# Four-layer transformer forward pass with attention, gated convolution and feed-forward blocks

A Trainium2 kernel in Tile, and a series of changes to it. Each change is traced through the code, then its result is given.

The kernel keeps the 256-token residual `h` transposed in SBUF and runs four layers, each an `nsa`, `moba` or `conv` mixer followed by `ffn`, then a final norm and store. Weights arrive as one stream of 128 × 128 tiles, eight to a part; `take` walks the stream by `self.pos` and splits the current part and up to four ahead of it into a float32r high part (`whi`) and the remainder (`wlo`), except that "F" parts stay whole in float32. TensorE sums high·high, high·low and low·high products in PSUM banks of the tags "A", "B" and "C", while the Scalar, Vector and GpSimd engines split operands, scale, normalise and form softmax. The root-mean-square factor is applied after a projection, or before it for the products of `ffn` from `f` 7 on, from sums that `rms_sums` forms during the first projection of each block; the final norm has no projection. Semaphores and slots come from the tile accesses: a new tile of a tag waits until every access to an earlier tile in its slot is done.

## The inputs

The reference program's inputs, by name, type and shape:

~~~text
x: float32 [1, 256, 1024]
norm_mix: float32 [4, 1024]
norm_ffn: float32 [4, 1024]
norm_final: float32 [1024]
ffn_w_gate: float32 [4, 1024, 2816]
ffn_w_up: float32 [4, 1024, 2816]
ffn_w_down: float32 [4, 2816, 1024]
nsa_w_in: float32 [2, 1024, 2608]
nsa_w_out: float32 [2, 1024, 1024]
nsa_cmp_pos_k: float32 [2, 32, 64]
nsa_cmp_pos_v: float32 [2, 32, 64]
nsa_cmp_k_w1: float32 [2, 2048, 256]
nsa_cmp_k_w2: float32 [2, 256, 64]
nsa_cmp_v_w1: float32 [2, 2048, 256]
nsa_cmp_v_w2: float32 [2, 256, 64]
moba_w_in: float32 [1, 1024, 3072]
moba_w_out: float32 [1, 1024, 1024]
conv_w_in: float32 [1, 1024, 3072]
conv_w: float32 [1, 3, 1024]
conv_w_out: float32 [1, 1024, 1024]
~~~

## The kernel

This version passes the check below.

~~~python
from contextlib import ExitStack
import numpy as np
import concourse.bass as bass
import concourse.tile as tile
from concourse import mybir
from concourse.masks import make_identity
F32 = mybir.dt.float32
F32R = mybir.dt.float32r
AF = mybir.ActivationFunctionType
OP = mybir.AluOpType
AX = mybir.AxisListType
PSUM = bass.MemoryType.PSUM
P = 128
D = 1024
S = 256
KT = D // P
NT = S // P
DFF = 2816
FT = DFF // P
DH = 64
EPS = 1e-6
QSCALE = 0.125
NEG = -3.0e38
PART = 8
LAYERS = range(4)
AHEAD = 5
RAW_BUFS = 4
W_BUFS = 5
PR_BUFS = 4
FF_BUFS = 24
ROW_BUFS = 7
PT_BUFS = 5
PS_BUFS = {"A": 4, "B": 3, "C": 1}
NSA_ORDER = ("A K0 q K3 F q F K1 F q F E G K2 q C c0 s D q s T t0 V q s T P q P s T P q T s "
             "c1 s P T t1 s P T s P T P T P").split()
MOBA_ORDER = ("V0 k k V1 q q k k s s q q T s k q s P T k T P q s P T q q P T k s T k s P s P T T P P").split()
LO = {"V": "vp", "q": "vp", "nsa_out": "p", "moba_out": "vvvp", "G": "vvp", "K": "vp", "A": "vp", "moba_q": "p", "moba_V": "vp", "moba_k": "vvvp"}
HI = {"q": "aav", "A": "aav", "G": "aav", "K": "av", "nsa_out": "a", "moba_out": "v", "moba_k": "avv", "moba_V": "aav", "moba_q": "avv", "V": "a"}
OUT_BANKS = "AAAB"
CMP_BANK = "B"
GELU = "vector"
CONE = "vector"
NPAIR = 8
NCMP = 15
TANH_C = 0.7978845608028654
class Kernel:
    def __init__(self, ctx, tc, ap):
        self.tc, self.nc, self.ap = tc, tc.nc, ap
        self.const = ctx.enter_context(tc.tile_pool(name="const", bufs=1))
        self.wp = ctx.enter_context(tc.tile_pool(name="wp", bufs=3))
        self.work = ctx.enter_context(tc.tile_pool(name="work", bufs=2))
        self.ps = ctx.enter_context(tc.tile_pool(name="ps", bufs=2, space=PSUM))
        self.pos = 0
        self.raw = {}
        self.parts = {}
        self.nblk = ap["w"].shape[0]
        self.names = [step for step, name, _, c in stream()
                      for _ in range(len(c) // P * (FT if name == "ffn_w_down" else 4 if step == "F" else KT))][::PART]
        self.n = 0
    def uid(self, s):
        self.n += 1
        return f"{s}_{self.n}"
    def sb(self, shape, tag, dt=F32, bufs=2):
        return self.work.tile(shape, dt, tag=tag, name=self.uid(tag), bufs=bufs)
    def ff(self, shape, dt=F32R):
        return self.work.tile(shape, dt, tag="ff", name=self.uid("ff"), bufs=FF_BUFS)
    def row(self):
        return self.sb([P, S], "row", bufs=ROW_BUFS)
    def bank(self, tag):
        return self.ps.tile([P, 512], F32, tag=tag, name=self.uid("ps" + tag), bufs=PS_BUFS[tag])
    def load_part(self, q, cut=1):
        t = self.wp.tile([P, PART * P], F32, tag="raw", name=f"raw{q}", bufs=RAW_BUFS)
        n = PART * P // cut
        for i in range(cut):
            self.nc.sync.dma_start(t[:, i * n:(i + 1) * n], self.ap["w"][q, :, i * n:(i + 1) * n])
        self.raw[q] = t
    def split_part(self, q):
        nc = self.nc
        if self.names[q] == "F":
            t = self.wp.tile([P, PART * P], F32, tag="whi", name=f"wf{q}", bufs=W_BUFS)
            nc.sync.dma_start(t, self.ap["w"][q])
            self.parts[q] = (t, t)
            return
        if q not in self.raw:
            self.load_part(q)
        src = self.raw.pop(q)
        hi = self.wp.tile([P, PART * P], F32R, tag="whi", name=f"whi{q}", bufs=W_BUFS)
        lo = self.wp.tile([P, PART * P], F32R, tag="wlo", name=f"wlo{q}", bufs=W_BUFS)
        lo_eng, hi_eng = (e.get(self.names[q], d) for e, d in ((LO, "v"), (HI, "a")))
        eng = {"p": nc.gpsimd, "v": nc.vector}[lo_eng[q % len(lo_eng)]]
        copy = {"a": nc.scalar.copy, "v": nc.vector.tensor_copy}[hi_eng[q % len(hi_eng)]]
        n = PART * P // (2 if q < 4 else 1)
        for o in range(0, PART * P, n):
            c = slice(o, o + n)
            copy(hi[:, c], src[:, c])
            eng.tensor_tensor(out=lo[:, c], in0=src[:, c], in1=hi[:, c].bitcast(F32), op=OP.subtract)
        self.parts[q] = (hi, lo)
    def take(self, n=1):
        q, o = divmod(self.pos, PART)
        assert o + n <= PART
        for x in range(q, min(q + AHEAD, self.nblk)):
            if x not in self.parts:
                self.split_part(x)
        self.pos += n
        hi, lo = self.parts[q]
        return hi[:, o * P:(o + n) * P], lo[:, o * P:(o + n) * P]
    def mm3(self, out, wt, act, first, last):
        mm = self.nc.tensor.matmul
        mm(out, wt[0], act[0], start=first, stop=False)
        mm(out, wt[0], act[1], start=False, stop=False)
        mm(out, wt[1], act[0], start=False, stop=last)
    def group_wide(self, outs, acts):
        mm = self.nc.tensor.matmul
        m, n = len(outs), len(acts)
        todo = [(k, o) for k in range(n) for o in range(m)]
        while todo:
            size = min(PART - self.pos % PART, len(todo))
            run = [(k, o, self.take()) for k, o in todo[:size]]
            todo = todo[size:]
            if not todo and self.sums is None:
                self.rms_sums()
            def high(of):
                for k, o, w in of:
                    mm(outs[o], w[0], acts[k].rearrange("p i s -> p (i s)"), start=(k == 0), stop=(k == n - 1))
            high(x for x in run if x[0] < n - 1)
            for k, o, w in run:
                mm(outs[o][:, :S], w[1], acts[k][:, 0, :], start=False, stop=False)
            high(x for x in run if x[0] == n - 1)
    def group(self, outs, acts):
        n = len(acts)
        for k, a in enumerate(acts):
            if k == n - 1 and self.sums is None:
                self.rms_sums()
            for o in outs:
                self.mm3(o, self.take(), (a[:, 0, :], a[:, 1, :]), k == 0, k == n - 1)
    def split(self, dst, src):
        self.nc.scalar.copy(dst[:, 0], src)
        self.nc.vector.tensor_tensor(out=dst[:, 1], in0=src, in1=dst[:, 0].bitcast(F32), op=OP.subtract)
    def prep(self, k, norm):
        nc = self.nc
        h = self.h[k]
        g = self.gain[:, norm, k:k + 1]
        if k == 0:
            self.at = [None] * KT
            self.scaled_rows = []
            self.ssq = None
        if norm < 8:
            a = self.work.tile([P, 2, S], F32R, tag="at", name=self.uid("at"), bufs=8)
            nc.vector.tensor_scalar(a[:, 0, :], h, g, None, op0=OP.mult)
            nc.vector.scalar_tensor_tensor(a[:, 1, :], h, g, a[:, 0, :].bitcast(F32), op0=OP.mult, op1=OP.subtract)
            self.at[k] = a
        else:
            hg = self.row()
            nc.vector.tensor_scalar(hg, h, g, None, op0=OP.mult)
            self.scaled_rows.append(hg)
        if k == 0:
            self.ssq = self.sb([P, S], "ssq", bufs=1)
            nc.scalar.activation(self.ssq, h, AF.Square)
            return
        sq = self.row()
        nc.scalar.activation(sq, h, AF.Square)
        if k < KT - 1:
            nc.gpsimd.tensor_tensor(out=self.ssq, in0=self.ssq, in1=sq, op=OP.add)
        else:
            self.sq = sq
    def turn_rows(self, k):
        if k == 0:
            self.turned = [[self.bank(c) for _ in range(NT)] for c in "AB"]
        for t in range(NT):
            c = slice(k % 4 * P, (k % 4 + 1) * P)
            self.nc.tensor.transpose(self.turned[k // 4][t][:, c], self.scaled_rows[k][:, t * P:(t + 1) * P],
                                     self.ident)
    def rms_sums(self):
        nc = self.nc
        pt = self.sums = self.bank("C" if self.norm == 8 else "B")
        for t in range(NT):
            c = slice(t * P, (t + 1) * P)
            nc.tensor.matmul(pt[:, t:t + 1], self.ssq[:, c], self.ones, start=True, stop=False)
            nc.tensor.matmul(pt[:, t:t + 1], self.sq[:, c], self.ones, start=False, stop=True)
    def rms_tokens(self):
        nc = self.nc
        v = self.sb([P, NT], "var")
        nc.vector.tensor_scalar(v, self.sums[:, :NT], 1.0 / D, EPS, op0=OP.mult, op1=OP.add)
        self.rstd = self.sb([P, NT], "rstd")
        nc.gpsimd.tensor_tensor(out=self.rstd, in0=v, in1=self.mhalf, op=OP.pow)
    def rms_rows(self):
        nc = self.nc
        pb = self.bank("B")
        for t in range(NT):
            nc.tensor.transpose(pb[:, t * P:(t + 1) * P], self.rstd[:, t:t + 1].to_broadcast([P, P]), self.ident)
        self.rb = self.sb([P, S], "rb", bufs=1)
        nc.vector.tensor_copy(self.rb, pb[:, :S])
    def begin(self, norm):
        self.norm, self.sums, self.rstd, self.rb = norm, None, None, None
        self.late = []
        return self.at
    def project(self, puts, at):
        ps = [self.bank("AABB"[i])[:, :S] for i in range(len(puts))]
        self.group(ps, at)
        self.late += zip(puts, ps)
        if self.rstd is None:
            self.rms_tokens()
            return
        if self.rb is None:
            self.rms_rows()
        for put, p in self.late:
            put(p)
        self.late = []
    def out_proj(self, acts, norm):
        m = 0
        for n in (4, 1, 1, 1, 1):
            ps = [self.bank(OUT_BANKS[i]) for i in range(n)]
            self.group_wide(ps, acts)
            for i, p in enumerate(ps):
                h = self.h[m + i]
                self.nc.vector.tensor_tensor(out=h, in0=p[:, :S], in1=h, op=OP.add)
                self.nc.vector.tensor_tensor(out=h, in0=p[:, S:], in1=h, op=OP.add)
            for i in range(n):
                self.prep(m + i, norm)
            if norm == 8:
                for k in range(max(m - 4, 0), m + n - 4):
                    self.turn_rows(k)
            m += n
    def normed(self, k, norm):
        nc = self.nc
        if k % 2 == 0:
            self.pair = self.sb([P, 2, 2, S], "pt", F32R, bufs=PT_BUFS)
        a, x = self.pair[:, k % 2], self.row()
        nc.vector.scalar_tensor_tensor(x, self.h[k], self.gain[:, norm, k:k + 1], self.rb, op0=OP.mult, op1=OP.mult)
        self.split(a, x)
        return a
    def ffn(self, norm):
        nc = self.nc
        hs, at, final = [], self.begin(norm), []
        def half(dst, p, scale):
            nc.scalar.copy(dst, p[:, S:])
            nc.vector.tensor_tensor(out=dst, in0=p[:, :S], in1=dst, op=OP.add)
            if scale:
                nc.vector.tensor_tensor(out=dst, in0=dst, in1=self.rb, op=OP.mult)
        def act(pg, pu, scale):
            gu = self.sb([P, 2, S], "gu")
            sg, hf = self.row(), self.row()
            half(gu[:, 0, :], pg, scale)
            nc.scalar.activation(sg, gu[:, 0, :], AF.Silu)
            half(gu[:, 1, :], pu, scale)
            nc.vector.tensor_tensor(out=hf, in0=sg, in1=gu[:, 1, :], op=OP.mult)
            h2 = self.ff([P, 2, S])
            self.split(h2, hf)
            hs.append(h2)
        def products(f, a):
            p = [self.bank(c) for c in ("AA", "CB", "AA", "AA", "BB")[f - 2 if f < 4 else 2 + f % 3]]
            for o in p:
                self.group_wide([o], a)
            return p
        ps = [self.bank(c) for c in "AABB"]
        self.group_wide(ps, at)
        self.rms_tokens()
        p = products(2, at)
        self.rms_rows()
        for f in range(2):
            act(ps[2 * f], ps[2 * f + 1], True)
        for f in range(2, FT):
            late = f < 7
            if f > 2:
                p = products(f, at if late else final)
            act(*p, late)
            if len(final) < KT:
                final += [self.normed(len(final) + i, norm) for i in range(2)]
        self.out_proj(hs, norm + 1)
    def scaled(self, p):
        f = self.row()
        self.nc.vector.tensor_tensor(out=f, in0=p, in1=self.rb, op=OP.mult)
        return f
    def values(self, at, put):
        ws = [self.take(4) for _ in range(KT)]
        ps = [self.bank("A") for _ in range(NT)]
        mm = self.nc.tensor.matmul
        for k, a in enumerate(at):
            if k == KT - 1 and self.sums is None:
                self.rms_sums()
            for t, p in enumerate(ps):
                s = slice(t * P, (t + 1) * P)
                mm(p, a[:, 0, s], ws[k][0], start=(k == 0), stop=False)
                mm(p, a[:, 0, s], ws[k][1], start=False, stop=False)
                mm(p, a[:, 1, s], ws[k][0], start=False, stop=(k == KT - 1))
        if self.rstd is None:
            self.rms_tokens()
        for t, p in enumerate(ps):
            put(t, p)
    def softmax(self, cols, gates):
        nc = self.nc
        pr = self.sb([P, 3 * S], "pr", bufs=PR_BUFS)
        mn = self.sb([P, 4], "mn", bufs=3)
        den = self.sb([P, 4], "den", bufs=3)
        rc = self.sb([P, 4], "rc", bufs=3)
        for j, (src, c) in enumerate(cols):
            n = c.stop - c.start
            nc.vector.tensor_tensor_reduce(pr[:, c], src, self.mask[:, S - n:], -QSCALE, 3.0e38, OP.add, OP.min,
                                           mn[:, j:j + 1])
        for j, (src, c) in enumerate(cols):
            nc.scalar.activation(pr[:, c], pr[:, c], AF.Exp, bias=mn[:, j:j + 1],
                                 scale=-1.0, accum_out=den[:, j:j + 1])
        nc.vector.reciprocal(rc, den)
        for j, (src, c) in enumerate(cols):
            nc.gpsimd.tensor_scalar(pr[:, c], pr[:, c], rc[:, j:j + 1], gates[j], op0=OP.mult, op1=OP.mult)
        return pr
    def steps(self, order, does):
        n = {}
        for step in order:
            k = step[0]
            n[k] = int(step[1:]) if step[1:] else n.get(k, -1) + 1
            does[k](n[k])
    def put_keys(self, dst, p):
        nc = self.nc
        f = self.scaled(p)
        for i in range(2):
            r = slice(i * DH, (i + 1) * DH)
            nc.scalar.copy(dst[r, 0, i, :], f[r])
            nc.vector.tensor_tensor(out=dst[r, 1, i, :], in0=f[r], in1=dst[r, 0, i, :].bitcast(F32), op=OP.subtract)
    def pad_keys(self):
        for kt in self.keys:
            for a in range(2):
                self.nc.gpsimd.memset(kt[(1 - a) * DH:(2 - a) * DH, :, a, :].bitcast(F32), 0.0)
    def moba(self, norm):
        nc, at = self.nc, self.begin(norm)
        mm = nc.tensor.matmul
        v = [[], []]
        def put_values(t, p):
            r = self.rstd[:, t:t + 1]
            for c in range(2):
                x = self.ff([P, 2, S])
                src = p[:, c * S:(c + 1) * S]
                nc.scalar.activation(x[:, 0, :], src, AF.Identity, scale=r)
                nc.vector.scalar_tensor_tensor(x[:, 1, :], src, r, x[:, 0, :].bitcast(F32), op0=OP.mult,
                                               op1=OP.subtract)
                v[t].append(x)
        qs, outs, prs, pend = [], [], [], []
        def project_k(p):
            self.project([lambda x: self.put_keys(self.keys[p % 4], x)], at)
        def project_q(p):
            q = self.ff([P, 2, S])
            self.project([lambda x: self.split(q, self.scaled(x))], at)
            qs.append(q)
        def scores(p):
            q, kt = qs[p], self.keys[p % 4]
            s = []
            for t in range(NT):
                n = (t + 1) * P
                o = self.bank("A")[:, :2 * n].rearrange("p (a s) -> p a s", a=2)
                c = slice(t * P, (t + 1) * P)
                mm(o, q[:, 0, c], kt[:, 0, :, :n], start=True, stop=False)
                mm(o, q[:, 1, c], kt[:, 0, :, :n], start=False, stop=False)
                mm(o, q[:, 0, c], kt[:, 1, :, :n], start=False, stop=True)
                s.append(o)
            cols = [(s[t][:, i], slice((t + i) * S if t else i * P, (t + i + 1) * S if t else (i + 1) * P))
                    for t in range(NT) for i in range(2)]
            prs.append(self.softmax(cols, [1.0] * 4))
        def turn(p):
            pr = prs[p]
            b0, b1 = self.bank("B"), self.bank("B")
            for i in range(2):
                nc.tensor.transpose(b0[:, i * S:i * S + P], pr[:, i * P:(i + 1) * P], self.ident)
                o = (1 + i) * S
                nc.tensor.transpose(b0[:, i * S + P:(i + 1) * S], pr[:, o:o + P], self.ident)
                nc.tensor.transpose(b1[:, i * P:(i + 1) * P], pr[:, o + P:o + S], self.ident)
            t0 = self.sb([P, 2, 512], "pt", F32R, bufs=PT_BUFS)
            t1 = self.sb([P, 2, S], "pt", F32R, bufs=PT_BUFS)
            self.split(t0, b0)
            self.split(t1, b1[:, :S])
            pend.append((t0, t1))
        def weigh(p):
            t0, t1 = pend[p]
            o = self.bank("C")
            c = slice((p % 2) * P, (p % 2 + 1) * P)
            v0, v1 = ([v[t][p // 2][:, i, c] for i in range(2)] for t in range(2))
            self.mm3(o, v0, (t0[:, 0], t0[:, 1]), True, False)
            x = [t1[:, i].rearrange("p (a s) -> p a s", a=2) for i in range(2)]
            self.mm3(o.rearrange("p (a s) -> p a s", a=2)[:, :, P:], v1, x, False, True)
            d = self.ff([P, 2, S])
            for i in range(2):
                r = slice(i * DH, (i + 1) * DH)
                src = o[r, i * S:(i + 1) * S]
                nc.scalar.copy(d[r, 0, :], src)
                nc.vector.tensor_tensor(out=d[r, 1, :], in0=src, in1=d[r, 0, :].bitcast(F32), op=OP.subtract)
            outs.append(d)
        self.steps(MOBA_ORDER, {"V": lambda _: self.values(at, put_values), "k": project_k, "q": project_q,
                                "s": scores, "T": turn, "P": weigh})
        self.out_proj(outs, norm + 1)
    def nsa(self, j, norm):
        nc, at = self.nc, self.begin(norm)
        mm = nc.tensor.matmul
        w2 = self.sb([P, 2, 2, P], "w2", bufs=1)
        nc.sync.dma_start(w2, self.ap["w2"][j])
        pos = self.sb([P, 2, 16], "pos", bufs=1)
        nc.sync.dma_start(pos, self.ap["cpos"][j])
        xs = [self.sb([P, 656], "pt", bufs=PT_BUFS) for _ in range(2)]
        for a in range(2):
            nc.gpsimd.memset(xs[a][:, 512:], 0.0)
            x = xs[a][:, 512:640].rearrange("p (r c) -> p r c", c=16)
            for i in range(2):
                nc.vector.tensor_copy(x[:, :, i], pos[:, a, 8 * i:8 * i + 8])
        def put_raw(a, gp):
            def put(p):
                f = self.scaled(p)
                for i in range(2):
                    src = f[i * DH:(i + 1) * DH].rearrange("p (c r i) -> p i r c", i=2, r=8)
                    o = (2 * gp + i) * P
                    dst = xs[a][:, o:o + P].rearrange("p (r c) -> p r c", c=16)
                    nc.vector.tensor_copy(dst[:DH], src[:, 0])
                    nc.scalar.copy(dst[DH:], src[:, 1])
            return put
        def project_raw(_):
            self.project([put_raw(a, gp) for a in range(2) for gp in range(2)], at)
        def put_keys(b, gp):
            def put(p):
                f = self.scaled(p)
                for i in range(2):
                    kk = self.keys[2 * gp + i]
                    r, o = slice(i * DH, (i + 1) * DH), slice((1 - i) * DH, (2 - i) * DH)
                    nc.scalar.copy(kk[r, 0, b, :], f[r])
                    nc.scalar.copy(kk[o, 0, b, :], f[r])
                    for eng, d in ((nc.vector, r), (nc.gpsimd, o)):
                        eng.tensor_tensor(out=kk[d, 1, b, :], in0=f[r], in1=kk[r, 0, b, :].bitcast(F32),
                                          op=OP.subtract)
            return put
        gates = self.sb([P, NT, 48], "gates", bufs=1)
        def put_gates(p):
            f = self.scaled(p)
            pg = self.bank("B")
            for t in range(NT):
                nc.tensor.transpose(pg[:, t * P:(t + 1) * P], f[:, t * P:(t + 1) * P], self.ident)
            nc.scalar.activation(gates, pg[:, :S].rearrange("p (t c) -> p t c", t=NT)[:, :, 80:], AF.Exp, scale=-1.0)
            nc.vector.tensor_scalar(gates, gates, 1.0, None, op0=OP.add)
            nc.vector.reciprocal(gates, gates)
        qs = []
        def project_q(_):
            q = self.ff([P, 2, S])
            def put(p):
                f = self.scaled(p)
                for i in range(2):
                    r, o = slice(i * DH, (i + 1) * DH), slice((1 - i) * DH, (2 - i) * DH)
                    nc.scalar.copy(q[r, i, :], f[r])
                    nc.vector.tensor_tensor(out=q[o, i, :], in0=f[r], in1=q[r, i, :].bitcast(F32), op=OP.subtract)
            self.project([put], at)
            qs.append(q)
        hidden, vc, zk = [], [], self.zk
        pc = []
        def compress(n):
            if n == 0:
                pc.append(self.bank("B")[:, :320].rearrange("p (n c) -> p n c", n=4))
            for jj in range(4 * n, 4 * n + 4):
                w = self.take(4)[0]
                for i in range(4):
                    a, hf = divmod(i, 2)
                    x = xs[a]
                    src = bass.AP(tensor=x.tensor, offset=x.offset + jj % 8 * 16 + jj // 8,
                                  ap=[list(x.ap[0]), [P, 5], [1, 16]])
                    mm(pc[0][:, 2 * hf + a], w[:, i * P:(i + 1) * P], src, start=(jj == 0 and i == 0),
                       stop=(jj == 15), skip_group_check=True)
        def activate(_):
            eng = getattr(nc, GELU)
            p4 = pc[0]
            pb = self.sb([P, 4], "pb", bufs=1)
            nc.vector.tensor_copy(pb, p4[:, :, 64])
            x, ht = self.row(), self.row()
            x4 = x.rearrange("p (n c) -> p n c", n=4)
            nc.vector.tensor_tensor(out=x4, in0=p4[:, :, :64], in1=pb[:, :, None].to_broadcast([P, 4, DH]), op=OP.add)
            nc.scalar.activation(ht, x, AF.Square)
            eng.tensor_scalar(ht, ht, 0.044715, 1.0, op0=OP.mult, op1=OP.add)
            eng.tensor_tensor(out=ht, in0=ht, in1=x, op=OP.mult)
            nc.scalar.activation(ht, ht, AF.Tanh, scale=TANH_C)
            eng.tensor_scalar(ht, ht, 1.0, 0.5, op0=OP.add, op1=OP.mult)
            eng.tensor_tensor(out=x, in0=ht, in1=x, op=OP.mult)
            hidden.append(x.rearrange("p (i c) -> p i c", i=2))
        def compress_keys(_):
            gt = hidden[0]
            pk = self.bank("B")
            for i in range(2):
                mm(pk[:, :DH], w2[:, 0, i, :], gt[:, i, :DH], start=(i == 0), stop=(i == 1))
            src = pk[:, :DH].rearrange("p (g c) -> p g c", g=4)
            nc.scalar.copy(zk[:, :, 112:128], src)
            nc.vector.tensor_tensor(out=zk[:, :, 240:256], in0=src, in1=zk[:, :, 112:128].bitcast(F32), op=OP.subtract)
        def compress_values(_):
            gt = hidden[0]
            pv = self.bank("B")
            reps = []
            for g in range(4):
                rep = self.row().rearrange("p (i a c) -> p i a c", i=2, c=16)
                c = slice(DH + g * 16, DH + g * 16 + 16)
                nc.vector.tensor_copy(rep, gt[:, :, None, c].to_broadcast([P, 2, 8, 16]))
                reps.append(rep)
                x = self.ff([P, 4, P])
                nc.gpsimd.memset(x.bitcast(F32), 0.0)
                vc.append(x)
            for g in range(4):
                for i in range(2):
                    mm(pv[:, g * P:(g + 1) * P], reps[g][:, i].rearrange("p a c -> p (a c)"), w2[:, 1, i, :],
                       start=(i == 0), stop=(i == 1))
            for g in range(4):
                x, o = vc[g], g * P
                for r in range(4):
                    rows = slice(r * 32, (r + 1) * 32)
                    nc.scalar.copy(x[rows, r, :DH], pv[rows, o:o + DH])
                    nc.vector.tensor_tensor(out=x[rows, r, DH:], in0=pv[rows, o + DH:o + P],
                                            in1=x[rows, r, :DH].bitcast(F32), op=OP.subtract)
        ptc = self.sb([P, 4, S], "ptc", F32R, bufs=1)
        phs = []
        def compressed(gp):
            p = self.bank(CMP_BANK)
            for i in range(8):
                q = qs[4 * gp + i // 2][:, i % 2, :]
                for n, c in enumerate((112, 240)):
                    mm(p[:, :S], zk[:, 2 * gp + i // 4, c - 16 * i:c - 16 * i + P], q, start=(i == 0 and n == 0),
                       stop=(i == 7 and n == 1))
            sc = self.row()
            nc.scalar.copy(sc, p[:, :S])
            pq = self.bank(CMP_BANK)
            for t in range(NT):
                nc.tensor.transpose(pq[:, t * P:(t + 1) * P], sc[:, t * P:(t + 1) * P], self.ident)
            pc = self.row()
            p3 = pc.rearrange("p (h c) -> p h c", c=16)
            nc.vector.tensor_tensor(out=pc, in0=pq[:, :S], in1=self.cneg, op=OP.add)
            mx = self.sb([P, 16], "cmx")
            bc = mx[:, :, None].to_broadcast([P, 16, 16])
            nc.vector.tensor_reduce(out=mx, in_=p3, op=OP.max, axis=AX.X)
            nc.vector.tensor_tensor(out=p3, in0=p3, in1=bc, op=OP.subtract)
            nc.scalar.activation(pc, pc, AF.Exp, scale=QSCALE)
            getattr(nc, CONE).tensor_tensor(out=pc, in0=pc, in1=self.cone, op=OP.mult)
            nc.vector.tensor_reduce(out=mx, in_=p3, op=OP.add, axis=AX.X)
            nc.vector.tensor_scalar(mx, mx, 1e-30, None, op0=OP.max)
            nc.vector.reciprocal(mx, mx)
            m2 = mx.rearrange("p (t h) -> p t h", t=NT)
            nc.vector.tensor_tensor(out=m2, in0=m2, in1=gates[:, :, 8 * gp:8 * gp + 8], op=OP.mult)
            nc.vector.tensor_tensor(out=p3, in0=p3, in1=bc, op=OP.mult)
            ph = self.sb([P, 16, 2, 16], "ph", F32R, bufs=1)
            nc.scalar.copy(ph[:, :, 0, :], p3)
            nc.vector.tensor_tensor(out=ph[:, :, 1, :], in0=p3, in1=ph[:, :, 0, :].bitcast(F32), op=OP.subtract)
            phs.append(ph)
        def turn_compressed(gp):
            ph = phs[gp]
            pf = ph.bitcast(F32).rearrange("p (t g r) i c -> p t g (r i c)", t=NT, g=2)
            pt = self.bank(CMP_BANK)
            for g in range(2):
                for t in range(NT):
                    nc.tensor.transpose(pt[:, g * S + t * P:g * S + (t + 1) * P], pf[:, t, g, :], self.ident)
            nc.scalar.copy(ptc[:, 2 * gp:2 * gp + 2, :], pt.rearrange("p (g s) -> p g s", g=2))
        v = [[], []]
        def put_values(t, p):
            r = self.rstd[:, t:t + 1]
            for b in range(2):
                v[t].append([])
                for gp in range(2):
                    x = self.ff([P, 2, 3, DH])
                    o = b * S + gp * P
                    src = p[:, o:o + P].rearrange("p (g d) -> p g d", g=2)
                    nc.scalar.activation(x[:, :, 0::2, :], src[:, :, None, :].to_broadcast([P, 2, 2, DH]),
                                         AF.Identity, scale=r)
                    nc.vector.scalar_tensor_tensor(x[:, :, 1, :], src, r, x[:, :, 0, :].bitcast(F32), op0=OP.mult,
                                                   op1=OP.subtract)
                    v[t][b].append(x.rearrange("p g i d -> p g (i d)"))
        def scores(p):
            kk = self.keys[p // 2]
            s0 = self.bank("A").rearrange("p (i b s) -> p i b s", i=2, b=2)
            s1 = [self.bank("A").rearrange("p (b s) -> p b s", b=2) for _ in range(2)]
            for i in range(2):
                for n in range(2):
                    mm(s0[:, i], qs[p][:, i, :P], kk[:, n, :, :P], start=(n == 0), stop=(n == 1))
            for i in range(2):
                for n in range(2):
                    mm(s1[i], qs[p][:, i, P:], kk[:, n], start=(n == 0), stop=(n == 1))
            prs.append([])
            for i in range(2):
                cols = [(s0[:, i, b], slice(b * P, (b + 1) * P)) for b in range(2)]
                cols += [(s1[i][:, b], slice((1 + b) * S, (2 + b) * S)) for b in range(2)]
                h = 2 * p + i
                g = [gates[:, t, 16 * (b + 1) + h:16 * (b + 1) + h + 1] for t in range(2) for b in range(2)]
                prs[p].append(self.softmax(cols, g))
        prs, pend, outs = [], [], []
        def turn(p):
            b0, b1 = [self.bank("B") for _ in range(2)], self.bank("B")
            for i, pr in enumerate(prs[p]):
                for b in range(2):
                    c = (1 + b) * S
                    nc.tensor.transpose(b0[b][:, i * S:i * S + P], pr[:, b * P:(b + 1) * P], self.ident)
                    nc.tensor.transpose(b0[b][:, i * S + P:(i + 1) * S], pr[:, c:c + P], self.ident)
                    nc.tensor.transpose(b1[:, b * S + i * P:b * S + (i + 1) * P], pr[:, c + P:c + S], self.ident)
            t0 = []
            for b in range(2):
                x = self.sb([P, 2, 512], "pt", F32R, bufs=PT_BUFS)
                self.split(x, b0[b])
                t0.append(x)
            t1 = self.sb([P, 2, 512], "pt", F32R, bufs=PT_BUFS)
            self.split(t1, b1)
            pend.append((t0, t1))
        def weigh(p):
            g, (t0, t1) = p // 2, pend[p]
            o = self.bank("C")
            o3 = o.rearrange("p (i s) -> p i s", i=2)
            for b in range(2):
                for n in range(2):
                    c = slice(n * DH, n * DH + P)
                    mm(o, v[0][b][g // 2][:, g % 2, c], t0[b][:, n], start=(b == 0 and n == 0), stop=False)
            for b in range(2):
                for n in range(2):
                    c = slice(n * DH, n * DH + P)
                    x = t1[:, n, b * S:(b + 1) * S].rearrange("p (i s) -> p i s", i=2)
                    mm(o3[:, :, P:], v[1][b][g // 2][:, g % 2, c], x, start=False, stop=False)
            for i in range(2):
                mm(o3[:, i], vc[g][:, 2 * (p % 2) + i, :], ptc[:, g, :], start=False, stop=(i == 1))
            low = self.sb([P, 2, S], "gu")
            nc.scalar.copy(low[DH:], o3[DH:])
            f = self.row()
            for i in range(2):
                nc.vector.tensor_tensor(out=f[i * DH:(i + 1) * DH], in0=o3[:DH, i], in1=low[DH:, i], op=OP.add)
            d = self.ff([P, 2, S])
            self.split(d, f)
            outs.append(d)
        def project_keys(i):
            self.project([put_keys(i // 2, i % 2)], at)
        self.steps(NSA_ORDER, {
            "A": project_raw, "K": project_keys, "G": lambda _: self.project([put_gates], at),
            "F": compress, "E": activate, "C": compress_keys, "D": compress_values, "q": project_q,
            "c": compressed, "s": scores,
            "V": lambda _: self.values(at, put_values), "t": turn_compressed, "T": turn, "P": weigh})
        self.out_proj(outs, norm + 1)
    def conv(self, norm):
        nc, at = self.nc, self.begin(norm)
        outs = []
        def puts(c):
            cg, y = self.row(), self.row()
            zt = self.sb([P, 2 * S], "gu")
            nc.gpsimd.memset(zt[:, :2], 0.0)
            z = zt[:, 2:S + 2]
            def put_c(x):
                nc.vector.tensor_tensor(out=cg, in0=x, in1=self.rb, op=OP.mult)
                nc.gpsimd.tensor_tensor(out=cg, in0=cg, in1=self.rb, op=OP.mult)
            def put_u(x):
                nc.vector.tensor_tensor(out=z, in0=x, in1=cg, op=OP.mult)
                cw = self.cw
                nc.vector.tensor_scalar(y, z, cw[:, c, 2:3], None, op0=OP.mult)
                nc.vector.scalar_tensor_tensor(y, zt[:, 1:S + 1], cw[:, c, 1:2], y, op0=OP.mult, op1=OP.add)
                nc.vector.scalar_tensor_tensor(y, zt[:, 0:S], cw[:, c, 0:1], y, op0=OP.mult, op1=OP.add)
                nc.gpsimd.tensor_tensor(out=y, in0=y, in1=self.rb, op=OP.mult)
            def put_b(x):
                f = self.row()
                nc.vector.tensor_tensor(out=f, in0=x, in1=y, op=OP.mult)
                d = self.ff([P, 2, S])
                self.split(d, f)
                outs.append(d)
            return put_c, put_u, put_b
        for c in range(KT):
            if c == 0:
                self.project(puts(c), at)
            else:
                for put in puts(c):
                    self.project([put], at)
        self.out_proj(outs, norm + 1)
    def run(self):
        nc, const, ap = self.nc, self.const, self.ap
        self.gain = const.tile([P, 9, KT], F32, tag="gain", name="gain")
        nc.scalar.dma_start(self.gain, ap["gain"])
        self.h = []
        x = const.tile([P, KT, S], F32, tag="h", name="h")
        for k in range(KT):
            self.h.append(x[:, k, :])
        n = PART * P // 2
        for k in range(0, KT, 2):
            nc.sync.dma_start(x[:, k:k + 2, :], ap["xt"][:, k:k + 2, :])
            q = k // 4
            if k % 4 == 0:
                self.raw[q] = self.wp.tile([P, PART * P], F32, tag="raw", name=f"raw{q}", bufs=RAW_BUFS)
            c = slice(k % 4 // 2 * n, (k % 4 // 2 + 1) * n)
            nc.sync.dma_start(self.raw[q][:, c], ap["w"][q, :, c])
        for q in range(2, RAW_BUFS):
            self.load_part(q)
        def load(name, shape):
            t = const.tile(shape, F32, tag=name, name=name)
            nc.sync.dma_start(t, ap[name])
            return t
        self.mask = load("mask", [P, S])
        self.cneg = load("cneg", [P, S])
        self.cone = load("cone", [P, S])
        self.cw = load("cw", [P, KT, 3])
        self.ident = const.tile([P, P], F32, tag="ident", name="ident")
        make_identity(nc, self.ident)
        self.ones = const.tile([P, 1], F32, tag="ones", name="ones")
        nc.vector.memset(self.ones, 1.0)
        warm = const.tile([P, 1], F32, tag="warm", name="warm")
        nc.scalar.activation(warm, self.ones, AF.Exp)
        self.mhalf = const.tile([P, NT], F32, tag="mhalf", name="mhalf")
        nc.vector.memset(self.mhalf, -0.5)
        self.keys = [const.tile([P, 2, 2, S], F32R, tag=f"keys{i}", name=f"keys{i}") for i in range(4)]
        self.zk = const.tile([P, 4, 368], F32R, tag="zk", name="zk")
        nc.gpsimd.memset(self.zk.bitcast(F32), 0.0)
        for k in range(KT):
            self.prep(k, 0)
        for i in LAYERS:
            if i % 3 == 0:
                self.nsa(i // 3, 2 * i)
            elif i % 3 == 1:
                self.moba(2 * i)
            else:
                self.conv(2 * i)
            if i == 0:
                self.pad_keys()
            self.ffn(2 * i + 1)
        self.begin(8)
        for k in range(4, KT - 1):
            self.turn_rows(k)
        self.rms_sums()
        self.turn_rows(KT - 1)
        self.rms_tokens()
        for t in range(NT):
            for hf in range(2):
                o = self.ff([P, 512], F32)
                src, r = self.turned[hf][t], self.rstd[:, t:t + 1]
                if hf:
                    nc.scalar.activation(o, src, AF.Identity, scale=r)
                else:
                    nc.vector.tensor_scalar(o, src, r, None, op0=OP.mult)
                nc.sync.dma_start(ap["out"][t * P:(t + 1) * P, hf * 512:(hf + 1) * 512], o)
        assert self.pos == self.nblk * PART
def wide_tiles(w, cols):
    k, n = w.shape[0] // P, len(cols) // P
    return w[:, cols].reshape(k, P, n, P).transpose(0, 2, 1, 3).reshape(k * n, P, P)
def stream():
    r = lambda a, n: np.arange(a, a + n)
    out = lambda w, j, step: [(step, w, j, r(0, 512))] + [(step, w, j, r(m * P, P)) for m in range(4, KT)]
    s = []
    for i in LAYERS:
        j = i // 3
        n = {}
        if i % 3 == 0:
            for step in NSA_ORDER:
                k = step[0]
                n[k] = m = int(step[1:]) if step[1:] else n.get(k, -1) + 1
                cols = {"A": r(1024, 512), "K": r(1536 + m // 2 * 512 + m % 2 * P, P), "G": r(2480, P),
                        "V": np.concatenate([r(1792, 256), r(2304, 256)]), "q": r(m * P, P)}.get(k)
                if k == "F":
                    s.append((k, "nsa_cmp_w1", j, r(m * 512, 512)))
                elif cols is not None:
                    s.append((k, "nsa_w_in", j, cols))
            s += out("nsa_w_out", j, "nsa_out")
        elif i % 3 == 1:
            for step in MOBA_ORDER:
                k = step[0]
                n[k] = m = int(step[1:]) if step[1:] else n.get(k, -1) + 1
                cols = {"V": r(2048 + m * 512, 512), "k": r(1024 + m * P, P), "q": r(m * P, P)}.get(k)
                if cols is not None:
                    s.append(("moba_" + k, "moba_w_in", j, cols))
            s += out("moba_w_out", j, "moba_out")
        else:
            s.append(("conv", "conv_w_in", j, np.concatenate([r(b, P) for b in (1024, 2048, 0)])))
            for c in range(1, KT):
                s += [("conv", "conv_w_in", j, r(b + c * P, P)) for b in (1024, 2048, 0)]
            s += out("conv_w_out", j, "conv_out")
        s.append(("ffn", "ffn_gate_up", i, np.concatenate([r(c, P) for c in (0, DFF, P, DFF + P)])))
        for f in range(2, FT):
            s += [("ffn", "ffn_gate_up", i, r(b + f * P, P)) for b in (0, DFF)]
        s += out("ffn_w_down", i, "down")
    return s
def tiles(x):
    x = dict(x)
    x["ffn_gate_up"] = np.concatenate([x["ffn_w_gate"], x["ffn_w_up"]], axis=2)
    x["nsa_cmp_w1"] = np.concatenate([x["nsa_cmp_k_w1"], x["nsa_cmp_v_w1"]], axis=2)
    ts = []
    for step, name, j, c in stream():
        w = x[name][j]
        ts.append(wide_tiles(w[c], np.arange(512)) if step == "F" else wide_tiles(w, c))
    t = np.concatenate(ts)
    assert t.shape[0] % PART == 0
    return np.ascontiguousarray(t.reshape(-1, PART, P, P).transpose(0, 2, 1, 3)).reshape(-1, P, PART * P)
def layout(x):
    t = np.arange(S)
    own = np.where(np.arange(P)[:, None] >= np.arange(P)[None, :], 0.0, NEG)
    mask = np.concatenate([np.zeros((P, P)), own], axis=1).astype(np.float32)
    ends = np.arange(16) * 16 + 31
    ok = (ends[None, :] <= t[:, None]) & (np.arange(16) < NCMP)[None, :]
    ok = np.broadcast_to(ok.reshape(NT, P, 1, 16), (NT, P, 8, 16)).transpose(1, 0, 2, 3).reshape(P, S)
    gain = np.concatenate([np.stack([x["norm_mix"], x["norm_ffn"]], axis=1).reshape(8, D), x["norm_final"][None]])
    w2k = np.stack([x["nsa_cmp_k_w2"], x["nsa_cmp_k_w2"]], axis=2).reshape(2, 2, P, P)
    w2v = np.stack([x["nsa_cmp_v_w2"], x["nsa_cmp_v_w2"]], axis=2).reshape(2, 2, P, P)
    cpos = np.stack([x["nsa_cmp_pos_k"], x["nsa_cmp_pos_v"]], axis=1)
    return {
        "w": tiles(x),
        "xt": x["x"][0].T.reshape(KT, P, S).transpose(1, 0, 2),
        "gain": gain.reshape(9, KT, P).transpose(2, 0, 1),
        "mask": mask,
        "cneg": np.where(ok, 0.0, NEG).astype(np.float32),
        "cone": ok.astype(np.float32),
        "w2": np.stack([w2k, w2v], axis=1).transpose(0, 3, 1, 2, 4),
        "cpos": cpos.reshape(2, 2, 16, 2, DH).transpose(0, 3, 4, 1, 2).reshape(2, P, 2, 16),
        "cw": x["conv_w"][0].reshape(3, KT, P).transpose(2, 1, 0),
    }
def kernel(**inputs):
    import concourse.bacc as bacc
    from concourse.bass_utils import run_bass_kernel_spmd
    nc = bacc.Bacc("TRN2", target_bir_lowering=False, num_devices=1)
    arrays, ap = {}, {}
    for name, a in layout({k: np.asarray(v) for k, v in inputs.items()}).items():
        a = np.ascontiguousarray(a)
        arrays[f"in_{name}"] = a
        ap[name] = nc.dram_tensor(f"in_{name}", a.shape, mybir.dt.from_np(a.dtype), kind="ExternalInput").ap()
    ap["out"] = nc.dram_tensor("out", (S, D), F32, kind="ExternalOutput").ap()
    with tile.TileContext(nc) as tc, ExitStack() as ctx:
        Kernel(ctx, tc, ap).run()
    r = run_bass_kernel_spmd(nc, [arrays], core_ids=[0])
    return np.ascontiguousarray(r.results[0]["out"]).reshape(1, S, D)
~~~

## The check

Each version is built for the chip and then run in the instruction-level simulator with its race detector on. The run must end, and the outputs must be finite and agree with the reference within bounds. A version can fail by a data race (a PSUM bank conflict among them), a semaphore race, a deadlock, NaN or inf, wrong values, a read of memory that it has not written, or a refusal by the build. The simulator fills memory that was never written with NaN and refuses most reads of bytes that still belong to an earlier tile. Tile gives a tile its slot at its first write; tiles of one tag take their slots in the order in which the code first writes them, while other ready work may be reordered; a deadlock over slots is found when the kernel is built.

## Change 1, to the kernel above

~~~diff
--- before.py
+++ after.py
@@ -133,6 +133,15 @@
                 self.rms_sums()
             for o in outs:
                 self.mm3(o, self.take(), (a[:, 0, :], a[:, 1, :]), k == 0, k == n - 1)
+    def group_low_last(self, outs, acts):
+        mm = self.nc.tensor.matmul
+        tiles = [(a, i, self.take()) for a in acts for i in range(len(outs))]
+        for n, (a, i, w) in enumerate(tiles):
+            for part in range(2):
+                mm(outs[i], w[0], a[:, part, :], start=(n < len(outs) and part == 0), stop=False)
+        self.rms_sums()
+        for n, (a, i, w) in enumerate(tiles):
+            mm(outs[i], w[1], a[:, 0, :], start=False, stop=(n >= len(tiles) - len(outs)))
     def split(self, dst, src):
         self.nc.scalar.copy(dst[:, 0], src)
         self.nc.vector.tensor_tensor(out=dst[:, 1], in0=src, in1=dst[:, 0].bitcast(F32), op=OP.subtract)
@@ -160,7 +169,7 @@
         sq = self.row()
         nc.scalar.activation(sq, h, AF.Square)
         if k < KT - 1:
-            nc.gpsimd.tensor_tensor(out=self.ssq, in0=self.ssq, in1=sq, op=OP.add)
+            (nc.gpsimd if norm else nc.vector).tensor_tensor(out=self.ssq, in0=self.ssq, in1=sq, op=OP.add)
         else:
             self.sq = sq
     def turn_rows(self, k):
@@ -196,7 +205,7 @@
         return self.at
     def project(self, puts, at):
         ps = [self.bank("AABB"[i])[:, :S] for i in range(len(puts))]
-        self.group(ps, at)
+        (self.group if self.pos else self.group_low_last)(ps, at)
         self.late += zip(puts, ps)
         if self.rstd is None:
             self.rms_tokens()
~~~

The change adds `group_low_last`, which takes all tiles of the first projection and issues their `w[1]` matmuls after `rms_sums`, and moves norm 0's `ssq` adds to the Vector engine. Two things are to be checked: whether `whi` and `wlo` slots can be freed for the parts that `take` splits ahead of those matmuls, and whether each bank in `outs` accumulates all three products after one `start`.

The first `project` call has `self.pos` 0 and four `puts`, so `tiles` takes 8 × 4 = 32 weights, parts 0 to 3. The first `take` splits parts 0 to 4 into the five slots that `W_BUFS = 5` gives each tag; the takes at positions 8, 16 and 24 add parts 5, 6 and 7. Those writes wait for the matmuls on parts 0, 1 and 2. These matmuls, and `rms_sums` between them, read only parts 0 to 3, `at`, `ssq`, `sq` and `ones`. Ready matmuls may be scheduled ahead of a split that lacks a slot, so the slots come free and no circle forms.

`ps` is two "A" and two "B" banks, one per output. Output `i` gets `start` only at `n == i` with `part == 0`. Fifteen more `w[0]` matmuls follow, then eight `w[1]` matmuls, the last with `stop`. `rms_sums` writes the third "B" bank, so its `start` clears no bits in `outs`. Weights are taken with `acts` outside and outputs inside, as in `group`, so all 24 products reach their own output.

Verdict: it passes the check.

Result: the version passed the check.

## Change 2, to the kernel above

~~~diff
--- before.py
+++ after.py
@@ -209,12 +209,11 @@
     def out_proj(self, acts, norm):
         m = 0
         for n in (4, 1, 1, 1, 1):
-            ps = [self.bank(OUT_BANKS[i]) for i in range(n)]
-            self.group_wide(ps, acts)
+            ps = [self.bank(OUT_BANKS[i])[:, :S] for i in range(n)]
+            self.group(ps, acts)
             for i, p in enumerate(ps):
                 h = self.h[m + i]
-                self.nc.vector.tensor_tensor(out=h, in0=p[:, :S], in1=h, op=OP.add)
-                self.nc.vector.tensor_tensor(out=h, in0=p[:, S:], in1=h, op=OP.add)
+                self.nc.vector.tensor_tensor(out=h, in0=p, in1=h, op=OP.add)
             for i in range(n):
                 self.prep(m + i, norm)
             if norm == 8:
~~~

The change makes `out_proj` accumulate through `group` into `[:, :S]` of each bank and add that one half to `h`, instead of using `group_wide` and adding two halves. Two things are to be checked: whether `group` calls `take` in the tile order that `stream` lays out for the output weights, and whether the first `S` columns receive all three products of the split operands.

`out` in `stream` lists columns 0 to 511 and then four blocks of 128, and `wide_tiles` orders tiles with the row block outside and the column block inside. `out_proj` asks for 4, 1, 1, 1 and 1 outputs, and `group` loops over `acts` outside and `outs` inside with one `take` per pair. Eight `acts` use 32 + 4 × 8 = 64 tiles, and the 22 of `ffn` use 88 + 4 × 22 = 176. Both equal what `stream` lays out, so every tile meets its own activation and output.

Each entry of `acts` is `[P, 2, S]`, high part first. `mm3` sends `wt[0]` with `act[0]`, `wt[0]` with `act[1]` and `wt[1]` with `act[0]` to the same `o`, which is `[:, :S]`. Only the first of these at `k == 0` has `start`, and each output owns its bank, three "A" and one "B" for four outputs and one "A" for a single output, so no other `start` clears its bits. The one add into `h` reads exactly these `S` columns, which hold all three products.

Verdict: it passes the check.

Result: the version passed the check.

## Change 3, to the kernel above

~~~diff
--- before.py
+++ after.py
@@ -384,8 +384,7 @@
                 nc.vector.tensor_tensor(out=d[r, 1, :], in0=src, in1=d[r, 0, :].bitcast(F32), op=OP.subtract)
             outs.append(d)
         self.steps(MOBA_ORDER, {"V": lambda _: self.values(at, put_values), "k": project_k, "q": project_q,
-                                "s": scores, "T": turn, "P": weigh})
-        self.out_proj(outs, norm + 1)
+                                "s": scores, "T": turn, "P": weigh, "O": lambda n: self.out_step(n, outs, norm + 1)})
     def nsa(self, j, norm):
         nc, at = self.nc, self.begin(norm)
         mm = nc.tensor.matmul
~~~

The change removes the `out_proj` call at the end of `moba` and adds an "O" entry, calling `out_step`, to the dictionary given to `steps`. Two things are to be checked: whether the steps in `MOBA_ORDER` still consume the `moba_w_out` tiles so that `pos` ends at `nblk * PART`, and whether `h` and `at` are updated from `outs` before `ffn` begins.

`MOBA_ORDER` holds only steps that begin with V, k, q, s, T or P, and `steps` calls `does[k]` for those alone, so the "O" lambda never runs. `stream` still appends `out("moba_w_out", j, "moba_out")`, 32 + 32 = 64 tiles or eight parts. `take` follows `self.pos`, so from layer 1's `ffn` on every take is eight parts behind the stream.

Without `out_proj`, `h` gets nothing from `outs` and `ffn(3)` receives the `at` made for norm 2. This second fault raises nothing while the code is traced, and the build stops before the kernel is run.

Layer 3 is `nsa` again. Ahead of its first "F" stand A with four parts and K0, q and K3 with one each, seven in all. Eight behind, `compress(0)` takes the last "down" part of layer 2. `split_part` makes `F32` weights only for the name "F", so this `hi` is `F32R`, while `src` views `xs`, which is `F32`. The matmul in `compress` mixes the two dtypes, which the build does not accept.

Verdict: the build refuses it.

Result: the version was refused by the build.

~~~text
AssertionError: matmul: lhsT has dtype dt.float32r and rhs dt.float32; when either input is float32 or float32r both must have the same dtype (the compiler back end fails NEFF generation with NCC_IBIR034 "Mixing of 32-bit and non-32-bit Matmult inputs not supported"); tensor_copy one operand into a tile of the other's dtype
  line 698, in run: self.nsa(i // 3, 2 * i)
  line 619, in nsa: self.steps(NSA_ORDER, {
  line 312, in steps: does[k](n[k])
  line 457, in compress: mm(pc[0][:, 2 * hf + a], w[:, i * P:(i + 1) * P], src, start=(jj == 0 and i == 0),
~~~

## Change 4, to the kernel above

~~~diff
--- before.py
+++ after.py
@@ -115,17 +115,19 @@
         todo = [(k, o) for k in range(n) for o in range(m)]
         while todo:
             size = min(PART - self.pos % PART, len(todo))
-            run = [(k, o, self.take()) for k, o in todo[:size]]
-            todo = todo[size:]
-            if not todo and self.sums is None:
+            run, todo = todo[:size], todo[size:]
+            if run[-1][0] == n - 1 and self.sums is None:
                 self.rms_sums()
-            def high(of):
-                for k, o, w in of:
-                    mm(outs[o], w[0], acts[k].rearrange("p i s -> p (i s)"), start=(k == 0), stop=(k == n - 1))
-            high(x for x in run if x[0] < n - 1)
-            for k, o, w in run:
+            ws = [self.take() for _ in run]
+            def high(stop):
+                for (k, o), w in zip(run, ws):
+                    mm(outs[o], w[0], acts[k].rearrange("p i s -> p (i s)"), start=(k == 0), stop=stop and k == n - 1)
+            if todo:
+                high(False)
+            for (k, o), w in zip(run, ws):
                 mm(outs[o][:, :S], w[1], acts[k][:, 0, :], start=False, stop=False)
-            high(x for x in run if x[0] == n - 1)
+            if not todo:
+                high(True)
     def group(self, outs, acts):
         n = len(acts)
         for k, a in enumerate(acts):
~~~

The change reorders `group_wide`: each run issues all `w[0]` matmuls before the `w[1]` ones, except the last run, which issues them after, and `rms_sums` precedes the takes. Two things are to be checked: whether each output's last `w[0]` matmul gets `stop` at every run boundary, and whether each output's `start` matmul precedes its `w[1]` matmuls for every size of `outs` and `acts`.

`high` receives a true `stop` only in the last run and applies it where `k == n - 1`. Four outputs and eight `acts` make four runs of eight pairs, the last with `k` 6 and 7 for every output; one output and 22 `acts` also end at `k` 21 in the last run. Every output gets its `stop`.

Layer 0's `out_proj` then passes one output and eight `acts`. `self.pos` is a multiple of 8, so the only run is also the last, and `if todo:` skips `high(False)`. Eight `w[1]` matmuls with `start=False` come first. With four "A" slots in turn, this bank follows the second `s1` of `scores(7)`, whose matmuls wrote all 512 columns and left their bits set. By the Trainium skill, page "PSUM — Partial Sum Buffer", such a matmul adds to the old data, so it reads bytes of an earlier tile, which the simulator refuses.

A chip would run on, but the later `start` at `k == 0` overwrites all 512 columns and drops the low products, a second fault met afterwards.

Verdict: it reads memory that it has not written, or goes out of bounds.

Result: the version read memory that it had not written, or went out of bounds.

~~~text
RuntimeError: Attempt to read data for psum tensor psA_289_2027 (id: 92) accessed memory that's potentially conflicting with
  - psA_244_1756 (line 70, 
~~~

## Change 5, on top of change 1

~~~diff
--- before.py
+++ after.py
@@ -27,6 +27,7 @@
 RAW_BUFS = 4
 W_BUFS = 5
 PR_BUFS = 4
+MOVES = 4
 FF_BUFS = 24
 ROW_BUFS = 7
 PT_BUFS = 5
@@ -46,6 +47,7 @@
 class Kernel:
     def __init__(self, ctx, tc, ap):
         self.tc, self.nc, self.ap = tc, tc.nc, ap
+        self.operands = ctx.enter_context(tc.tile_pool(name="operands", bufs=2))
         self.const = ctx.enter_context(tc.tile_pool(name="const", bufs=1))
         self.wp = ctx.enter_context(tc.tile_pool(name="wp", bufs=3))
         self.work = ctx.enter_context(tc.tile_pool(name="work", bufs=2))
@@ -53,6 +55,7 @@
         self.pos = 0
         self.raw = {}
         self.parts = {}
+        self.jobs = []
         self.nblk = ap["w"].shape[0]
         self.names = [step for step, name, _, c in stream()
                       for _ in range(len(c) // P * (FT if name == "ffn_w_down" else 4 if step == "F" else KT))][::PART]
@@ -63,7 +66,7 @@
     def sb(self, shape, tag, dt=F32, bufs=2):
         return self.work.tile(shape, dt, tag=tag, name=self.uid(tag), bufs=bufs)
     def ff(self, shape, dt=F32R):
-        return self.work.tile(shape, dt, tag="ff", name=self.uid("ff"), bufs=FF_BUFS)
+        return self.operands.tile(shape, dt, tag="ff", name=self.uid("ff"), bufs=FF_BUFS)
     def row(self):
         return self.sb([P, S], "row", bufs=ROW_BUFS)
     def bank(self, tag):
@@ -72,23 +75,23 @@
         t = self.wp.tile([P, PART * P], F32, tag="raw", name=f"raw{q}", bufs=RAW_BUFS)
         n = PART * P // cut
         for i in range(cut):
-            self.nc.sync.dma_start(t[:, i * n:(i + 1) * n], self.ap["w"][q, :, i * n:(i + 1) * n])
+            self.load = self.nc.sync.dma_start(t[:, i * n:(i + 1) * n], self.ap["w"][q, :, i * n:(i + 1) * n])
         self.raw[q] = t
     def split_part(self, q):
         nc = self.nc
         if self.names[q] == "F":
-            t = self.wp.tile([P, PART * P], F32, tag="whi", name=f"wf{q}", bufs=W_BUFS)
+            t = self.operands.tile([P, PART * P], F32, tag="whi", name=f"wf{q}", bufs=W_BUFS)
             nc.sync.dma_start(t, self.ap["w"][q])
             self.parts[q] = (t, t)
             return
         if q not in self.raw:
             self.load_part(q)
         src = self.raw.pop(q)
-        hi = self.wp.tile([P, PART * P], F32R, tag="whi", name=f"whi{q}", bufs=W_BUFS)
-        lo = self.wp.tile([P, PART * P], F32R, tag="wlo", name=f"wlo{q}", bufs=W_BUFS)
+        hi = self.operands.tile([P, PART * P], F32R, tag="whi", name=f"whi{q}", bufs=W_BUFS)
+        lo = self.operands.tile([P, PART * P], F32R, tag="wlo", name=f"wlo{q}", bufs=W_BUFS)
         lo_eng, hi_eng = (e.get(self.names[q], d) for e, d in ((LO, "v"), (HI, "a")))
-        eng = {"p": nc.gpsimd, "v": nc.vector}[lo_eng[q % len(lo_eng)]]
-        copy = {"a": nc.scalar.copy, "v": nc.vector.tensor_copy}[hi_eng[q % len(hi_eng)]]
+        eng = {"p": nc.gpsimd, "v": nc.vector}[lo_eng[q % len(lo_eng)] if q >= 4 else "v"]
+        copy = {"a": nc.scalar.copy, "v": nc.vector.tensor_copy}[hi_eng[q % len(hi_eng)] if q >= 4 else "a"]
         n = PART * P // (2 if q < 4 else 1)
         for o in range(0, PART * P, n):
             c = slice(o, o + n)
@@ -101,6 +104,8 @@
         for x in range(q, min(q + AHEAD, self.nblk)):
             if x not in self.parts:
                 self.split_part(x)
+        while self.jobs and self.jobs[0][0] <= q:
+            self.jobs.pop(0)[1]()
         self.pos += n
         hi, lo = self.parts[q]
         return hi[:, o * P:(o + n) * P], lo[:, o * P:(o + n) * P]
@@ -154,7 +159,7 @@
             self.scaled_rows = []
             self.ssq = None
         if norm < 8:
-            a = self.work.tile([P, 2, S], F32R, tag="at", name=self.uid("at"), bufs=8)
+            a = self.operands.tile([P, 2, S], F32R, tag="at", name=self.uid("at"), bufs=8)
             nc.vector.tensor_scalar(a[:, 0, :], h, g, None, op0=OP.mult)
             nc.vector.scalar_tensor_tensor(a[:, 1, :], h, g, a[:, 0, :].bitcast(F32), op0=OP.mult, op1=OP.subtract)
             self.at[k] = a
@@ -763,14 +768,17 @@
             for c in range(1, KT):
                 s += [("conv", "conv_w_in", j, r(b + c * P, P)) for b in (1024, 2048, 0)]
             s += out("conv_w_out", j, "conv_out")
-        s.append(("ffn", "ffn_gate_up", i, np.concatenate([r(c, P) for c in (0, DFF, P, DFF + P)])))
-        for f in range(2, FT):
-            s += [("ffn", "ffn_gate_up", i, r(b + f * P, P)) for b in (0, DFF)]
+        for g in range(0, FT, 4):
+            n = min(4, FT - g) * P
+            s.append(("ffn", "ffn_gate_up", i, np.concatenate([r(g * P, n), r(DFF + g * P, n)])))
         s += out("ffn_w_down", i, "down")
     return s
 def tiles(x):
     x = dict(x)
     x["ffn_gate_up"] = np.concatenate([x["ffn_w_gate"], x["ffn_w_up"]], axis=2)
+    rows = [np.arange(g * P, min(g + 4, FT) * P).reshape(4, -1, P // 4).transpose(1, 0, 2).ravel()
+            for g in range(0, FT, 4)]
+    x["ffn_w_down"] = x["ffn_w_down"][:, np.concatenate(rows)]
     x["nsa_cmp_w1"] = np.concatenate([x["nsa_cmp_k_w1"], x["nsa_cmp_v_w1"]], axis=2)
     ts = []
     for step, name, j, c in stream():
~~~

The change moves `whi`, `wlo`, `ff` and `at` tiles to an `operands` pool, adds a `jobs` queue, fixes early split engines, and regroups `ffn_gate_up` columns and `ffn_w_down` rows. Two things are to be checked: whether `ffn` and `out_proj` consume tiles in the order `stream` and `tiles` now produce, and whether `whi` and `wlo` slots in `operands` come free for the parts `take` splits ahead.

`stream` now lists eight column blocks per group (four in the last), gates `g` to `g + 3` and then the ups, and `wide_tiles` places all of a group's blocks inside each `k`. The first eight tiles are thus gates 0 to 3 and ups 0 to 3 for `k` 0. `ffn` still calls `group_wide(ps, at)` with four outputs, so its first run pairs them with `k` 0 and `k` 1, outputs 0 to 3. `ps[1]`, which `act` reads as up 0, receives gate 1, and the four up tiles of `k` 0 multiply `acts[1]`. The count stays 5 × 64 + 32 = 352, so no assertion notices.

`whi` and `wlo` keep five slots each. The 32 tiles of the first projection lie in parts 0 to 3, so the matmuls that free parts 0 to 2 need no waiting split and can be scheduled first. These slots come free.

A second fault follows in `out_proj`: `tiles` interleaves 32-row quarters of `ffn_w_down`, while `hs` keeps whole blocks. The gate and up sums are formed before it, so layer 0's `ffn` is already wrong.

Verdict: it gives wrong values.

Result: the version gave wrong values.

~~~text
output 0 (1, 256, 1024): relative error 1.118e+00 (under 2e-2 is asked for); farthest at (0, 144, 156): -8.410155296325684 for 6.906123638153076
~~~

## Change 6, on top of change 1

~~~diff
--- before.py
+++ after.py
@@ -27,6 +27,7 @@
 RAW_BUFS = 4
 W_BUFS = 5
 PR_BUFS = 4
+MOVES = 4
 FF_BUFS = 24
 ROW_BUFS = 7
 PT_BUFS = 5
@@ -46,6 +47,7 @@
 class Kernel:
     def __init__(self, ctx, tc, ap):
         self.tc, self.nc, self.ap = tc, tc.nc, ap
+        self.operands = ctx.enter_context(tc.tile_pool(name="operands", bufs=2))
         self.const = ctx.enter_context(tc.tile_pool(name="const", bufs=1))
         self.wp = ctx.enter_context(tc.tile_pool(name="wp", bufs=3))
         self.work = ctx.enter_context(tc.tile_pool(name="work", bufs=2))
@@ -87,8 +89,8 @@
         hi = self.wp.tile([P, PART * P], F32R, tag="whi", name=f"whi{q}", bufs=W_BUFS)
         lo = self.wp.tile([P, PART * P], F32R, tag="wlo", name=f"wlo{q}", bufs=W_BUFS)
         lo_eng, hi_eng = (e.get(self.names[q], d) for e, d in ((LO, "v"), (HI, "a")))
-        eng = {"p": nc.gpsimd, "v": nc.vector}[lo_eng[q % len(lo_eng)]]
-        copy = {"a": nc.scalar.copy, "v": nc.vector.tensor_copy}[hi_eng[q % len(hi_eng)]]
+        eng = {"p": nc.gpsimd, "v": nc.vector}[lo_eng[q % len(lo_eng)] if q >= 4 else "v"]
+        copy = {"a": nc.scalar.copy, "v": nc.vector.tensor_copy}[hi_eng[q % len(hi_eng)] if q >= 4 else "a"]
         n = PART * P // (2 if q < 4 else 1)
         for o in range(0, PART * P, n):
             c = slice(o, o + n)
@@ -811,7 +813,7 @@
         arrays[f"in_{name}"] = a
         ap[name] = nc.dram_tensor(f"in_{name}", a.shape, mybir.dt.from_np(a.dtype), kind="ExternalInput").ap()
     ap["out"] = nc.dram_tensor("out", (S, D), F32, kind="ExternalOutput").ap()
-    with tile.TileContext(nc) as tc, ExitStack() as ctx:
+    with tile.TileContext(nc, linearize=True) as tc, ExitStack() as ctx:
         Kernel(ctx, tc, ap).run()
     r = run_bass_kernel_spmd(nc, [arrays], core_ids=[0])
     return np.ascontiguousarray(r.results[0]["out"]).reshape(1, S, D)
~~~

The change adds a `MOVES` constant and an `operands` pool, fixes the engines that split the first four weight parts, and builds with `linearize=True`. Two things are to be checked: whether an `operands` pool from which no tile is taken leaves the other pools' allocation valid, and whether `whi` and `wlo` slots are released in the imposed order while `group_low_last` takes all its tiles before its matmuls.

`ff` and `prep` still take their tiles from `self.work`, and `split_part` takes its from `self.wp`. Slots belong to tags, and `operands` has no tag, so it reserves none and the other pools keep theirs. The engines fixed for `q` below 4 change who writes a part, not how many slots there are.

`group_low_last` builds `tiles` with 32 takes before its first matmul. The first `take` splits parts 0 to 4, which fills all five `whi` slots of `W_BUFS = 5`. The ninth has `q` 1 and splits part 5. Its raw slot is free, because part 1 has been split, but its `hi` tile needs a `whi` slot.

Part 0's `hi` is released only after the sixteen `w[0]` matmuls on its eight tiles. `linearize=True` keeps the code's order, in which these matmuls stand behind all 32 takes. The copy for part 5 waits for a slot, the slot waits for the matmuls, and the matmuls stand behind the copy. The matmuls on parts 1 to 4 come no earlier, so none of the five slots comes free.

Verdict: it deadlocks.

Result: the version deadlocked.

~~~text
DeadlockException: Deadlock detected!
Tile whi5_208 (needed by I-210, InstTensorCopy from kernel.py::97) is waiting for a slot of tag 'whi' of pool 'wp' (bufs=5); all of that tag's slots are held by whi0_176, whi1_182, whi2_188, whi3_194, whi4_202.
If the tiles on a line above must be live at the same time, raise bufs= for their tag or give some of them another tag.
  line 816, in kernel: with tile.TileContext(nc, linearize=True) as tc, ExitStack() as ctx:
~~~
